# A change to a kernel

A Trainium2 kernel in raw Bass. Each change is traced through the code before it is run; then its result is given, and at the end why.

## The inputs

From the reference program:

~~~python
D_MODEL = 1024
BATCH = 1
SEQ = 1024
DEPTH = 1
DEC_BATCH = 1
DEC_SEQ = 256
PAST_LEN = 128
GRID_W = 64
WIN_H = 8
WIN_W = 16
NA_HEADS = 8
NA_HEAD_DIM = 64
D_NA = NA_HEADS * NA_HEAD_DIM
RWKV_HEADS = 8
RWKV_HEAD_DIM = 64
D_RWKV = RWKV_HEADS * RWKV_HEAD_DIM
DECAY_LORA = 64
ICLR_LORA = 64
GATE_LORA = 128
N_DIR = 2
D_FF = 4 * D_MODEL
N_BRANCH = 2
D_SHIFT = 3 * D_RWKV + N_DIR * DECAY_LORA + N_DIR * ICLR_LORA + GATE_LORA
D_IN = 3 * D_NA + D_SHIFT + N_BRANCH * D_MODEL
RMS_EPS = 1e-6
GN_EPS = 64e-5
kernel_name = 'hybrid_natten_rwkv7_encoder'
_drawn_inputs = setup_inputs
def setup_inputs(seed: int = 0) -> dict:
    key = jax.random.key(seed)
    ks = jax.random.split(key, 32)
    f32 = jnp.float32
    def nrm(k, shape, scale):
        return jax.random.normal(k, shape, f32) * scale
    return {
        'x_prompt': nrm(ks[0], (BATCH, SEQ, D_MODEL), 1.0),
        'x_sample': nrm(ks[1], (DEC_BATCH, DEC_SEQ, D_MODEL), 1.0),
        'w_in': nrm(ks[2], (DEPTH, D_MODEL, D_IN), D_MODEL ** -0.5),
        'b_gate': nrm(ks[3], (DEPTH, N_BRANCH * D_MODEL), 0.1),
        'rpb': nrm(ks[4], (DEPTH, NA_HEADS, 2 * WIN_H - 1, 2 * WIN_W - 1), 0.1),
        'mu_prev': jax.random.uniform(ks[5], (DEPTH, D_SHIFT), f32, 0.0, 0.5),
        'mu_next': jax.random.uniform(ks[6], (DEPTH, D_SHIFT), f32, 0.0, 0.5),
        'w0': jax.random.uniform(ks[7], (DEPTH, N_DIR, D_RWKV), f32, -6.0, -0.5),
        'w2': nrm(ks[8], (DEPTH, N_DIR, DECAY_LORA, D_RWKV), 0.1),
        'a0': nrm(ks[9], (DEPTH, N_DIR, D_RWKV), 0.1),
        'a2': nrm(ks[10], (DEPTH, N_DIR, ICLR_LORA, D_RWKV), 0.1),
        'g2': nrm(ks[11], (DEPTH, GATE_LORA, D_RWKV), GATE_LORA ** -0.5),
        'k_k': 0.85 + nrm(ks[12], (DEPTH, D_RWKV), 0.02),
        'k_a': 1.0 + nrm(ks[13], (DEPTH, D_RWKV), 0.02),
        'r_k': nrm(ks[14], (DEPTH, RWKV_HEADS, RWKV_HEAD_DIM), 0.1),
        'ln_w': 1.0 + nrm(ks[15], (DEPTH, D_RWKV), 0.02),
        'ln_b': nrm(ks[16], (DEPTH, D_RWKV), 0.02),
        'w_proj_a': nrm(ks[17], (DEPTH, D_NA, D_MODEL), D_NA ** -0.5),
        'w_proj_b': nrm(ks[18], (DEPTH, D_RWKV, D_MODEL), D_RWKV ** -0.5),
        'w_out': nrm(ks[19], (DEPTH, D_MODEL, D_MODEL), D_MODEL ** -0.5),
        'w_up': nrm(ks[20], (DEPTH, D_MODEL, D_FF), D_MODEL ** -0.5),
        'w_down': nrm(ks[21], (DEPTH, D_FF, D_MODEL), D_FF ** -0.5),
        'norm_pre_mix': 1.0 + nrm(ks[22], (DEPTH, D_MODEL), 0.02),
        'norm_post_mix': 1.0 + nrm(ks[23], (DEPTH, D_MODEL), 0.02),
        'norm_pre_ffn': 1.0 + nrm(ks[24], (DEPTH, D_MODEL), 0.02),
        'norm_post_ffn': 1.0 + nrm(ks[25], (DEPTH, D_MODEL), 0.02),
    }
def setup_inputs(seed=0):
    import zlib
    import numpy as np
    out = dict(_drawn_inputs(seed))
    spreads = {}
    factors = {'k_k': 10.674,
     'k_a': 3.349,
     'ln_w': 11.079,
     'ln_b': 12.224,
     'norm_post_mix': 10.631,
     'norm_pre_ffn': 39.087,
     'norm_post_ffn': 58.468,
     'rpb': 6.24}
    for name, (base, spread) in spreads.items():
        noise = np.random.default_rng([zlib.crc32(name.encode()), seed]).standard_normal(out[name].shape)
        drawn = base * np.exp(spread * noise) if base else spread * noise
        out[name] = __import__('jax').numpy.asarray(drawn.astype(out[name].dtype))
    for name, factor in factors.items():
        out[name] = (out[name] * factor).astype(out[name].dtype)
    return out
~~~

## The kernel

This version passes the check below. Parts that the changes do not touch are left out, as marked.

~~~python
import concourse.bass as bass
from concourse import mybir
from contextlib import ExitStack
import math
F32, F32R = mybir.dt.float32, mybir.dt.float32r
ACT = mybir.ActivationFunctionType
ALU = mybir.AluOpType
AX = mybir.AxisListType
P = 128
D = 1024
KD = D // P
TP, TS = 1024, 256
T = TP + TS
# ... lines 14 to 18 left out
HD = 64
CT = 4
D_SH = 1920
E_SH = D_SH // P
# ... lines 23 to 25 left out
C = 64
NC = T // C
NC_P = TP // C
BT = 256
NB = T // BT
NB_P = TP // BT
GR = BT // C
STEPS = CT * NB
HALF = GR // 2
PAIRS = STEPS * 2
P_BANK, U_BANK, GRAM_BANK, TOK_BANK = 4, 5, 6, 7
# ... lines 37 to 49 left out
CN_N = 544
CS_G = BT
# ... lines 52 to 58 stand in the diff
    return ap.to_broadcast([ap.shape[0], n])
def split_tiles(ctx, nc, name, shape):
    return [ctx.enter_context(nc.sbuf_tensor(f"{name}{part}", shape, mybir.dt.float32r))[
        tuple(slice(None) for _ in shape)] for part in ("h", "l")]
class Steps:
    def __init__(self, eng, sem, base=0):
        self.eng, self.sem, self.base, self.n = eng, sem, base, 0
# ... lines 66 to 90 left out
def scan_mixer(nc, lora, params, cn_scan, w_proj, ident, ones, mean, by_heads, by_row, sT, ob, regions, wb, wb_raw):
    with ExitStack() as ctx:
        sb = carve(nc, regions)
        sems = []
        def sem(n):
            sems.append(nc.alloc_semaphore("sc_" + n))
# ... lines 97 to 106 stand in the diff
        placed = slice(0, 32 * NG)
        PARTS = 512 // C
        EXTRA = (3, P_BANK, U_BANK)
        GATE_BANK = (TOK_BANK, GRAM_BANK, 3)
        wl = sb("sc_lora", [P, CT, 5, P])
# ... lines 112 to 118 stand in the diff
        kk = [sb(f"sc_kk{n}", [P, T]) for n in range(2)]
        kds = [sb(f"sc_kds{n}", [P, T]) for n in range(2)]
        y = [sb(f"sc_y{n}", [P, T]) for n in range(2)]
        sq, bv = (sb(f"sc_{n}", [P, T]) for n in ("sq", "bv"))
        VT = sb("sc_vt", [P, NC, C])
        GM = [sb(f"sc_gm{g}", [P, 2, 4, C]) for g in range(GR)]
        TK = [sb(f"sc_tk{g}", [P, 2, 2, C]) for g in range(GR)]
        XYS = [sb(f"sc_xy{h}", [P, HALF, 2, 2, C]) for h in range(2)]
        XY = [XYS[g // HALF][:, g % HALF, :, :, :] for g in range(GR)]
        AI, Q1, PT, UT = ([sb(f"sc_{n}{g}", [P, 2, C]) for g in range(GR)]
                          for n in ("ai", "q", "pt", "ut"))
        S = [sb(f"sc_s{n}", [P, 2, C]) for n in range(2)]
        kept = sb("sc_kept", [P, 2, C])
        ps = ctx.enter_context(nc.psum_tensor("sc_ps", [P, 8, 512], F32))
        units = lambda b, lo, n: ps[:, b, lo:lo + 2 * n].rearrange("p (u t) -> p u t", u=2)
        two_banks = lambda b: ps[:, b:b + 2, :].rearrange("p b t -> p (b t)")
        apart = lambda b, at: ps[:, b:b + 2, at:at + C]
        side_by_side = lambda b, at: two_banks(b)[:, at:at + 2 * C].rearrange("p (u t) -> p u t", u=2)
        Y_AT, X_AT = 0, 1
        level_bank = [g % HALF * 2 for g in range(GR)]
        q_out = [apart(b, C) for b in level_bank]
        x_out = [side_by_side(b, 512 - C) for b in level_bank]
# ... lines 141 to 160 stand in the diff
        p_ps, p_ready, u_ps, u_ready, s_ps, s_ready, y_ps, y_ready = (
            sem("p_ps"), sem("p"), sem("u_ps"), sem("u"), sem("s_ps"), sem("s"), sem("y_ps"), sem("y"))
# ... lines 163 to 172 left out
        heads = (slice(0, HD), slice(HD, P))
# ... lines 174 to 176 left out
        def chunk(u, g):
            at = (g if u == 0 else GR - 1 - g) * C
            return slice(at, at + C)
        def tokens(i, u, g):
            at = (i if u == 0 else NB - 1 - i) * BT + chunk(u, g).start
            return slice(at, at + C)
# ... lines 183 to 193 left out
        def first_use(i, g):
            return 2 * (i * GR + g) < NC
# ... lines 196 to 212 left out
        def _(sp):
            for ct in range(CT):
                sp.dma_start(wl[:, ct, :, :], lora[ct, :, :, :]).then_inc(lora_in[ct], 16)
                if ct == 0:
                    sp.dma_start(cs[:, :], cn_scan).then_inc(cs_in, 16)
            for j in range(2):
                sp.dma_start(wb_raw[j], w_proj[j, :, CT * P:2 * CT * P]).then_inc(wb_in[j], 16)
        @block.gpsimd
        def _(pool):
# ... lines 222 to 235 stand in the diff
                nc.gpsimd.tensor_tensor(k, fac[:, :, :], both_blocks(raw_k, i), ALU.mult).then_inc(icl_used, 1)
                pool.wait_ge(icl_used, q)
# ... lines 238 to 240 left out
                elif 2 * i == NB - 1:
                    own.mark(nc.gpsimd.tensor_tensor(kd[:, i * BT:(i + 1) * BT], k[:, 0, :], k[:, 1, :],
# ... lines 243 to 255 left out
                if q >= 2:
                    pool.wait_ge(y_ps, (q - 1) * GR)
                    pool.wait_ge(s_ready, (q - 1) * GR)
                for u in range(2):
                    at = (i if u == 0 else NB - 1 - i) * BT
                    au, ku, cu = (by_chunk(ap) for ap in (a[:, u, :], kk[ct % 2][:, at:at + BT], cum[:, u, :]))
# ... lines 262 to 264 left out
                    nc.gpsimd.tensor_copy(au[:, :, edge_at], ku[:, :, edge_at])
                nc.gpsimd.tensor_copy(edge[q % 2][:, :, 0], cum[:, 0, C - 1:BT:C])
# ... lines 267 to 273 stand in the diff
                own.wait()
                own.mark(nc.gpsimd.tensor_tensor(k, fac[:, :, :], both_blocks(sT[:, CT, :], 0), ALU.mult))
# ... lines 276 to 278 left out
                nc.gpsimd.tensor_tensor(r, both_blocks(sT[:, 0, :], 0), cum[:, :, :], ALU.mult)
# ... lines 280 to 282 left out
                pool.wait_ge(first_b, 2)
                nc.gpsimd.tensor_copy(edge[0][:, :, 1], cum[:, 1, BT - C::-C]).then_inc(arr_ready, 1)
# ... lines 285 to 323 left out
        def _(pe):
            def lora_products(q):
# ... lines 326 to 329 left out
                for n, slab in enumerate((E_WL, E_AL)):
                    for u in range(2):
                        at = (i if u == 0 else NB - 1 - i) * BT
                        last = nc.tensor.matmul(lora_out(n, u), wl[heads[u], ct, 2 * n + u, :],
# ... lines 334 to 374 stand in the diff
                last.then_inc(flip_ps, 1)
            def level_q(q, l, g):
                n = q * GR + g
                if l == 0:
                    pe.wait_ge(x1_ready, n + 1)
                    if n >= HALF:
                        pe.wait_ge(xy_ready, nth(q, 0, g) - HALF)
# ... lines 382 to 388 left out
            def level_xy(q, l, g):
                pe.wait_ge(q_ready, nth(q, l, g))
                if l == 0:
                    pe.wait_ge(flipped, q * 2 + g // HALF + 1)
# ... lines 393 to 403 left out
            def state_in(q, g):
                i, n = q % NB, q * GR + g
                pe.wait_ge(tok_ready, n + 1)
                pe.wait_ge(xy_ready, nth(q, LEVELS - 1, g))
                if n:
                    pe.wait_ge(s_ready, n)
                    pe.wait_ge(y_ready, n)
                for u in range(2):
                    for rows in heads:
                        last = nc.tensor.matmul(p_out[across(rows, u), u, :], GM[g][rows, u, 2, :],
                                                values(q, u, g)[rows, :], start=True, stop=fresh(i, u, g))
                for u in range(2):
# ... lines 416 to 422 stand in the diff
                n = q * GR + g
                pe.wait_ge(p_ready, n + 1)
                for u in range(2):
                    for rows in heads:
                        at = across(rows, u)
                        last = nc.tensor.matmul(u_out[rows, u, :], XY[g][at, Y_AT, u, :], PT[g][at, u, :],
                                                start=True, stop=True)
                last.then_inc(u_ps, 1)
            def state_out(q, g):
                i, n = q % NB, q * GR + g
                pe.wait_ge(u_ready, n + 1)
# ... lines 434 to 442 left out
            def outputs(q, g):
                i, n = q % NB, q * GR + g
                for u in range(2):
                    new = fresh(i, u, g)
                    for rows in heads:
                        nc.tensor.matmul(o_out[rows, u, :], values(q, u, g)[rows, :], GM[g][rows, u, 3, :],
                                         start=True, stop=False)
# ... lines 450 to 456 stand in the diff
                last.then_inc(y_ps, 1)
            def full(bank, lhsT, rhs, p, done):
                w = GROUPS[p][1]
                nc.tensor.matmul(ps[:, bank, 0:w], lhsT, rhs[:, piece(p)], start=True, stop=True
                                 ).then_inc(done, 1)
            def by_head(bank, sq, done):
# ... lines 463 to 465 left out
                last.then_inc(done, 1)
            def back(bank, norm, p, done):
                w = GROUPS[p][1]
                nc.tensor.matmul(ps[:, bank, 0:w], by_row[place(p), :], norm[place(p), in_piece(p)], start=True, stop=True
                                 ).then_inc(done, 1)
# ... lines 471 to 492 left out
            def side(t, spot):
                if t < 1:
                    return
                ct, i = side_step(t)
                if t % 2 == 0 and has_side(ct, i):
                    if spot == 0:
                        piece_out(ct, i, 0, TOK_BANK)
                    if spot == 1:
                        taken(ct, i, 1)
                    if spot == 2:
                        piece_out(ct, i, 2, GRAM_BANK)
                    if spot == 5:
                        piece_out(ct, i, 1, TOK_BANK)
                    if spot == 3:
                        taken(ct, i, 2)
                    if spot == 4:
                        taken(ct, i, 3)
                if t % 2 and i == 0 and ct + 1 < CT:
                    if spot == 5:
                        pe.wait_ge(sqk_ready, (ct + 2) * NG)
                        by_head(TOK_BANK, sq, ss_ps)
                    if spot == 4:
                        pe.wait_ge(nrm_ready, ct + 2)
                if t % 2 and i == 1 and ct > 0:
                    if spot == 2:
                        pe.wait_ge(sqy_ready, ct * NG)
                        by_head(GRAM_BANK, sq, var_ps)
                    if spot == 3:
                        pe.wait_ge(std_ready, ct)
# ... lines 522 to 525 left out
            pe.wait_ge(cs_in, 16)
            for p in range(NG):
# ... lines 528 to 536 stand in the diff
            pe.wait_ge(kk_ready, NG)
            pe.wait_ge(rk_ready, CT)
# ... lines 539 to 541 left out
            for t in range(PAIRS + 1):
                levels, inner, more = t < PAIRS, t > 0, t < PAIRS - 1
                q, ga = t // 2, t % 2 * HALF
                gb = ga + 1
                qs, sa = (t - 1) // 2, (t + 1) % 2 * HALF
                sb_ = sa + 1
                qa = (t + 1) // 2
                ahead = t % 2 == 1 and q + 2 < STEPS
                if levels:
# ... lines 551 to 556 stand in the diff
                    level_xy(q, 0, gb)
# ... lines 558 to 563 stand in the diff
                    lora_products(q + 2)
                if levels:
                    level_q(q, 1, ga)
                    level_q(q, 1, gb)
                if inner:
                    state_out(qs, sa)
                    outputs(qs, sa)
# ... lines 571 to 588 stand in the diff
                    level_xy(q, 2, ga)
# ... lines 590 to 618 stand in the diff
                if t + 1 < PAIRS:
                    flip(qa, sa)
                    flip(qa, sb_)
            c = CT - 1
            pe.wait_ge(y_ready, STEPS * GR)
            pe.wait_ge(s_ready, STEPS * GR)
# ... lines 625 to 647 left out
        def _(act):
# ... lines 649 to 677 left out
            def k_norm(ct, bank):
                act.wait_ge(ss_ps, ct + 1)
                nc.scalar.activation(norms[0][placed, :], ps[placed, bank, :], ACT.Sqrt,
                                     bias=params[placed, PM_EPS + 2:PM_EPS + 3]).then_inc(nrm_ready, 1)
            def y_std(ct, bank):
                act.wait_ge(var_ps, ct + 1)
                nc.scalar.activation(norms[1][placed, :], ps[placed, bank, :], ACT.Sqrt, scale=1.0 / HD,
# ... lines 685 to 696 stand in the diff
                    return
                act.wait_ge(s_ready, n)
                for u in range(2):
                    last = nc.scalar.activation(kept[:, u, :], S[n % 2][:, u, :], ACT.Copy,
                                                scale=edge[q % 2][:, g, u:u + 1])
                last.then_inc(kept_ready, 1)
            def flip_copy(q, h):
                act.wait_ge(flip_ps, q * GR + h * HALF + HALF)
                nc.scalar.activation(XYS[h][:, :, Y_AT, 1, :], flips_out, ACT.Copy).then_inc(flipped, 1)
            def level_copy(q, l, g):
                act.wait_ge(xy_ps, nth(q, l, g))
                if l < LEVELS - 1:
                    nc.scalar.activation(XY[g][:, :, :, :].rearrange("p n u t -> p n (u t)"), yx_out[g],
                                         ACT.Copy).then_inc(xy_ready, 1)
                else:
                    nc.scalar.activation(XY[g][:, Y_AT, :, :], y_out[g], ACT.Copy).then_inc(xy_ready, 1)
            def p_copy(q, g):
                act.wait_ge(p_ps, q * GR + g + 1)
# ... lines 715 to 727 stand in the diff
                token_copy(0, g)
            lora_tanh(1, 0)
# ... lines 730 to 733 left out
            for t in range(PAIRS + 1):
                levels, inner, more = t < PAIRS, t > 0, t < PAIRS - 1
                q, ga = t // 2, t % 2 * HALF
                gb = ga + 1
                qs, sa = (t - 1) // 2, (t + 1) % 2 * HALF
                sb_ = sa + 1
                qa = (t + 1) // 2
# ... lines 741 to 758 left out
                if levels:
                    level_copy(q, 1, ga)
                    level_copy(q, 1, gb)
                if late:
                    decays(q + 1, 0)
# ... lines 764 to 776 stand in the diff
                    y_square(ct - 1, 0)
                if squares_y and t % 2:
                    y_std(ct - 1, GRAM_BANK)
                if t % 2 and i == 0 and ct + 1 < CT:
                    k_norm(ct + 1, TOK_BANK)
                if levels:
                    level_copy(q, 3, ga)
                    level_copy(q, 3, gb)
                if squares_y and t % 2 == 0:
                    y_square(ct - 1, 2)
# ... lines 787 to 799 stand in the diff
                nc.scalar.activation(ob[0][:, ct, :], sT[:, ct, :], ACT.Copy).then_inc(ob_high, 1)
            c = CT - 1
# ... lines 802 to 809 left out
            for j in range(2):
                act.wait_ge(wb_in[j], 16)
                nc.scalar.activation(wb[j][0], wb_raw[j], ACT.Copy).then_inc(wbh_done, 1)
            for p in range(NG):
                act.wait_ge(out_ready, c * NG + p + 1)
                nc.scalar.activation(ob[0][:, c, piece(p)], sT[:, c, piece(p)], ACT.Copy).then_inc(ob_high, 1)
        @block.vector
        def _(dve):
# ... lines 818 to 822 left out
            def cumulate(q, u):
                way = slice(None) if u == 0 else slice(None, None, -1)
                dve.wait_ge(lw_ready, q + 1)
                if q:
                    dve.wait_ge(arr_ready, q)
# ... lines 828 to 842 stand in the diff
                                        eye.unsqueeze(1).to_broadcast([P, 2, C]), ALU.add
                                        ).then_inc(ai_ready, 1)
                dve.wait_ge(ai_ready, n + 1)
                nc.vector.tensor_tensor(XY[g][:, Y_AT, :, :], AI[g][:, :, :], first, ALU.mult
                                        ).then_inc(y1_ready, 1)
            def turn(q, g):
                n = q * GR + g
                dve.wait_ge(y1_ready, n + 1)
                nc.vector.transpose(XY[g][:, X_AT, :, :].rearrange("p u t -> p (u t)"),
                                    XY[g][:, Y_AT, :, :].rearrange("p u t -> p (u t)")).then_inc(x1_ready, 1)
            def state(q, g):
# ... lines 854 to 856 left out
                if all(new):
                    nc.vector.tensor_tensor(S[(n + 1) % 2][:, :, :], s_out,
                                            edge[q % 2][:, g, :].unsqueeze(2).to_broadcast([P, 2, C]),
                                            ALU.mult).then_inc(s_ready, 1)
# ... lines 861 to 869 left out
                last.then_inc(s_ready, 1)
            def inverse(ready, turn, norm, done):
                dve.wait_ge(ready, turn + 1)
                nc.vector.reciprocal(norm[placed, :], norm[placed, :]).then_inc(done, PARTS)
            def inverse_part(ready, turn, norm, done, k):
                dve.wait_ge(ready, turn + 1)
                part = slice(k * C, (k + 1) * C)
                nc.vector.reciprocal(norm[placed, part], norm[placed, part]).then_inc(done, 1)
# ... lines 878 to 888 left out
            def bonus_out(ct, p, bank):
                dve.wait_ge(bonus_ps, ct * NG + turn_of(ct, p) + 1)
                nc.vector.tensor_tensor(bv[:, piece(p)], sT[:, ct + 2 * CT, piece(p)],
                                        ps[:, bank, 0:GROUPS[p][1]], ALU.mult).then_inc(bv_ready, 1)
# ... lines 893 to 915 left out
            def side(t, p, bank):
                if t and t % 2 == 0:
                    ct, i = side_step(t)
                    piece_in(ct, i, p, bank)
# ... lines 920 to 945 left out
            def start_group(q, g):
# ... lines 947 to 953 stand in the diff
                for u in range(2):
                    at = (NB - 1) * BT * u
                    au, ku, cu = (by_chunk(ap) for ap in (a[:, u, :], kk[0][:, at:at + BT], cum[:, u, :]))
# ... lines 957 to 960 left out
                dve.wait_ge(first_b, 1)
                nc.vector.tensor_tensor(b, b, neg[:, :, :], ALU.mult).then_inc(first_b, 1)
# ... lines 963 to 969 left out
            dve.wait_ge(cs_in, 16)
# ... lines 971 to 986 left out
            for t in range(PAIRS + 1):
                levels, inner, more = t < PAIRS, t > 0, t < PAIRS - 1
                q, ga = t // 2, t % 2 * HALF
                gb = ga + 1
                qs, sa = (t - 1) // 2, (t + 1) % 2 * HALF
                sb_ = sa + 1
                qa = (t + 1) // 2
# ... lines 994 to 1048 left out
def front(nc, a, params, cn, ident, st, H, sT, bias, at_s, at_r, v_even, v_odd):
    E_QK, NDR, NX = 2 * CT, 2 * WIN_H - 1, 4
    with ExitStack() as ctx:
# ... lines 1052 to 1054 left out
        sem = lambda n: ctx.enter_context(nc.semaphore("fr_" + n))
# ... lines 1056 to 1068 left out
        ps = ctx.enter_context(nc.psum_tensor("fr_ps", [P, 8, 512], F32))
# ... lines 1070 to 1124 left out
        def _(act):
            def high_v(k):
                if k % 2 == 0:
                    act.wait_ge(wv_in[k // 2], 16)
                nc.scalar.activation(wv[0][:, k, :], wv_raw[:, k, :], ACT.Copy).then_inc(wv_high, 1)
            def evict_v(n):
                act.wait_ge(v_ps, n + 1)
                nc.scalar.activation(v_even[:, n, :], pv[n % 2], ACT.Copy).then_inc(v_ready, 1)
# ... lines 1133 to 1138 left out
            def normal(m):
# ... lines 1140 to 1142 left out
                nc.scalar.activation(xn[m % 2], xs[m % NX], ACT.Copy, scale=st[:, m, 2:3]).then_inc(xn_ready, 1)
# ... lines 1144 to 1164 left out
            for e in range(E_QK):
                for g, (t0, tn) in enumerate(GROUPS):
                    u = e * NG + g
                    act.wait_ge(gemm, u + 1)
                    nc.scalar.activation(qk[:, e, t0:t0 + tn], ps[:, u % 8, 0:tn], ACT.Copy).then_inc(qk_ready, 1)
# ... lines 1170 to 1265 left out
def attention(nc, params, w_in, bias, v_even, v_odd, ident, qk, oT, at_r, gate_w, gate_raw):
    ROWS = []
    for base, tokens in ((0, TP), (TP, TS)):
        rows = tokens // GRID_W
# ... lines 1270 to 1274 left out
    NB = 4
    assert NR % NB == 0
    NODD = (TP - GRID_W) // P
    heads = [slice(h * HD, (h + 1) * HD) for h in range(2)]
    with ExitStack() as ctx:
        zero = params[:, PM_ZERO:PM_ZERO + 1]
        put = lambda n, floats, shape: placed(nc, "at_" + n, at_r + 4 * (NODD * CT * P + floats), shape)
        sem = lambda n: ctx.enter_context(nc.semaphore("at_" + n))
# ... lines 1283 to 1302 left out
        def _(sp):
            for p in range(CT):
                if p >= 2:
                    sp.wait_ge(biased, (p - 1) * NR)
                for h in range(2):
                    sp.dma_start(bias_x[p % 2][heads[1 - h], :], bias[heads[h], p, 0:TURN]).then_inc(bx_in[p % 2], 16)
# ... lines 1309 to 1383 left out
        def _(act):
            def copied(n):
# ... lines 1386 to 1389 left out
                nc.scalar.activation(prT[j][:, 0:nk], t_ps[j][:, 0:nk], ACT.Copy).then_inc(turned_c, 1)
# ... lines 1391 to 1434 left out
def gates_and_shifted(nc, w_in, w_proj, params, H, sT, at_s, at_r, w, w_raw, gm_dram):
# ... lines 1436 to 1438 left out
    with ExitStack() as ctx:
        zero = params[:, PM_ZERO:PM_ZERO + 1]
        put = lambda n, floats, shape, kind=F32, base=at_r: placed(nc, "gp_" + n, base + 4 * floats, shape, kind)
        sem = lambda n: ctx.enter_context(nc.semaphore("gp_" + n))
# ... lines 1443 to 1447 left out
        ps = ctx.enter_context(nc.psum_tensor("gp_ps", [P, 8, 512], F32))
# ... lines 1449 to 1534 left out
        def _(act):
            for k in range(CT):
                nc.scalar.activation(o[0][:, k, :], o_raw[:, k, :], ACT.Copy).then_inc(oh_done, 1)
            act.wait_ge(wa_in, 16)
            for c in range(KD):
                nc.scalar.activation(wa[0][:, c, :], wa_raw[:, c, :], ACT.Copy).then_inc(wah_done, 1)
# ... lines 1541 to 1554 left out
            for i in range(E_SH):
# ... lines 1556 to 1562 left out
                if i == 4:
                    act.wait_ge(shifted, 3)
                    nc.scalar.activation(sT[:, E_GL, :], sT[:, E_GL, :], ACT.Sigmoid).then_inc(lora_done, 1)
                    nc.scalar.activation(sT[:, E_WL, :], sT[:, E_WL, :], ACT.Tanh).then_inc(lora_done, 1)
            act.wait_ge(lora_done, 2)
        @block.vector
        def _(dve):
# ... lines 1570 to 1592 left out
            for i, e in enumerate(ORDER):
                j = i % 2
                for region, (lo, hi) in enumerate(((0, TP), (TP, T))):
# ... lines 1596 to 1600 left out
                    nc.vector.scalar_tensor_tensor(
                        acc[j][:, lo + 1:hi], raw[j][:, lo:hi - 1], params[:, PM_MUP + e:PM_MUP + e + 1],
                        acc[j][:, lo + 1:hi], ALU.mult, ALU.add).then_inc(prev_added, 1)
# ... lines 1604 to 1607 left out
                nc.vector.tensor_copy(sT[:, e, TP - 1:T:TS], acc[j][:, TP - 1:T:TS]).then_inc(shifted, 1)
            dve.wait_ge(shifted, E_SH)
def merge_and_feed_forward(nc, a, params, ident, st, H, ob, wb, wb_raw, at_h, at_s, at_r, gm_dram, x1_dram, out):
    w_proj, w_out, gains, w_up, w_down = (a[n] for n in ("w_proj", "w_out", "gains", "w_up", "w_down"))
    with ExitStack() as ctx:
        zero = params[:, PM_ZERO:PM_ZERO + 1]
        sem = lambda n: ctx.enter_context(nc.semaphore("ff_" + n))
        ps = ctx.enter_context(nc.psum_tensor("ff_ps", [P, 8, 512], F32))
# ... lines 1616 to 1840 left out
        def _(act):
            for c in range(KD):
                if c + 2 < KD:
                    act.wait_ge(wb_in[(c + 2) % 4], (1 if c < 4 else 2) * 16)
                    nc.scalar.activation(wb[(c + 2) % 4][0], wb_raw[(c + 2) % 4], ACT.Copy).then_inc(wbh_done, 1)
# ... lines 1846 to 1855 left out
            for n in range(NT):
# ... lines 1857 to 1860 left out
                nc.scalar.activation(s[:, 1:2], s[:, 0:1], ACT.Sqrt, scale=1.0 / D, bias=eps).then_inc(rms1, 1)
# ... lines 1862 to 1864 left out
                nc.scalar.activation(s[:, 4:5], s[:, 3:4], ACT.Sqrt, scale=1.0 / D, bias=eps).then_inc(rms2, 1)
            def high_of(g, u):
# ... lines 1867 to 1873 left out
                nc.scalar.activation(G[0][:, m, t0:t0 + tn], sq[v % 2][:, 0:tn], ACT.Copy).then_inc(g_high, 1)
            for g in range(FG):
                for u in range(NU + 1):
                    if u < NU:
# ... lines 1878 to 1882 left out
                        nc.scalar.activation(rl[v % 2][:, 0:tn], ps[:, b, 0:tn], ACT.Relu).then_inc(relu, 1)
                    if u >= 1:
                        high_of(g, u - 1)
            for n in range(NT):
# ... lines 1887 to 1892 left out
                nc.scalar.activation(s[:, 7:8], s[:, 6:7], ACT.Sqrt, scale=1.0 / D, bias=eps).then_inc(rms, 1)
# ... lines 1894 to 1902 left out
        def _(dve):
# ... lines 1904 to 1961 left out
            def add(g, d):
# ... lines 1963 to 1966 left out
                if g:
                    dve.wait_ge(added, v - ND + 1)
                    nc.vector.tensor_tensor(own, own, ps[:, 4 + v % 4, :], ALU.add).then_inc(added, 1)
                else:
                    nc.vector.tensor_copy(own, ps[:, 4 + v % 4, :]).then_inc(added, 1)
# ... lines 1972 to 1975 left out
            def scale(n):
# ... lines 1977 to 2016 left out
def encoder(nc, a, out):
    dram = lambda n, s: nc.dram_tensor(n, s, F32).ap()
    x1_dram, gm_dram = dram("x1_dram", [T, D]), dram("gm_dram", [KD, P, 2, T])
    with ExitStack() as ctx:
        sb = lambda n, s: ctx.enter_context(nc.sbuf_tensor(n, s, F32))
# ... lines 2022 to 2030 left out
        sT = sb("sT", [P, E_SH, T])
# ... lines 2032 to 2051 left out
def host_constants():
    import numpy as np
    eye = np.eye(P, dtype=np.float32)
    heads = np.kron(np.eye(2, dtype=np.float32), np.ones((HD, HD), np.float32))
# ... lines 2056 to 2060 left out
    reset = np.ones(BT, np.float32)
    reset[::C] = 0
    one = np.eye(C, dtype=np.float32)
    i = np.arange(C)
    s, t = i[:, None], i[None, :]
    before = [s < t, s > t]
    joins = lambda d, b: ((s // b == t // b) & (s // (b // 2) != t // (b // 2)) & before[d]).astype(np.float32)
# ... lines 2068 to 2078 stand in the diff
    ok = (c[None, :] >= start[:, None]) & (c[None, :] < start[:, None] + WIN_W)
    cm = np.tile(np.where(ok, 0.0, NEG).astype(np.float32)[::-1], (2, 1))
    return cn.astype(np.float32), np.ascontiguousarray(cs), np.ascontiguousarray(cm)
def host_layout(a):
# ... lines 2083 to 2087 left out
    rows = lambda w: np.ascontiguousarray(
        w.reshape(w.shape[0] // P, P, w.shape[1]).transpose(1, 0, 2))
# ... lines 2090 to 2107 left out
    cn, cs, cm = host_constants()
# ... lines 2109 to 2131 left out
~~~

## The check

Each version is built for the chip and then run in the instruction-level simulator with its race detector on. The run must end, and the outputs must be finite and agree with the reference within bounds. A version can fail by a data race, a semaphore race, a deadlock, NaN or inf, wrong values, a read of memory that it has not written, or a refusal by the build. The simulator fills memory that was never written with NaN and refuses most reads of bytes that still belong to an earlier tile.

## Change 1, to the kernel above

~~~diff
--- before.py
+++ after.py
@@ -52,7 +52,7 @@
 CS_F = CS_G + 2 * 4 * C
 CS_L = CS_F + 2 * C
 CS_I = CS_L + LEVELS * 2 * C
-CS_N = CS_I + 2 * C
+CS_N = CS_I + C
 E_B0, E_G0 = 12, 27
 E_WL, E_AL, E_GL = 12, 13, 14
 def bcast(ap, n):
@@ -97,10 +97,10 @@
             return sems[-1]
         cs = sb("sc_cs", [P, CS_N])
         reset = cs[:, 0:BT]
-        gmask = cs[:, CS_G:CS_G + 2 * 4 * C]
+        gmask = cs[:, CS_G:CS_G + 2 * 4 * C].rearrange("p (u n t) -> p u n t", u=2, t=C)
         first = cs[:, CS_F:CS_F + 2 * C].rearrange("p (u t) -> p u t", u=2)
         joins = cs[:, CS_L:CS_L + LEVELS * 2 * C].rearrange("p (l t) -> p l t", l=LEVELS)
-        eye, neg_eye = cs[:, CS_I:CS_I + C], cs[:, CS_I + C:CS_I + 2 * C]
+        eye = cs[:, CS_I:CS_I + C]
         place = lambda p: slice(32 * p, 32 * p + 2)
         full_piece = lambda p: slice(min(GROUPS[p][0], T - 512), min(GROUPS[p][0], T - 512) + 512)
         in_piece = lambda p: slice(512 - GROUPS[p][1], 512)
@@ -112,7 +112,14 @@
         k1a, half_bias = sb("sc_k1a", [P, CT]), sb("sc_hb", [P, CT, 4])
         rk_ones = sb("sc_rk", [P, CT, P])
         norms = [sb(f"sc_n{n}", [P, 512]) for n in range(2)]
-        AR = [sb(f"sc_ar{n}", [P, 4, 2, BT]) for n in range(2)]
+        planes = sb("sc_planes", [P, 5, 2, BT])
+        BK = [sb(f"sc_bk{n}", [P, 2, 2, BT]) for n in range(2)]
+        EYE_AT = 2
+        A_AT = (0, EYE_AT + 1)
+        AR = [[planes[:, A_AT[j] + n, :, :] for n in range(2)] + [BK[j][:, n, :, :] for n in range(2)]
+              for j in range(2)]
+        moving = [planes[:, 0:3, :, :], planes[:, EYE_AT:EYE_AT + 3, :, :]]
+        a_at, eye_col = (0, C), (2 * C, 0)
         edge = [sb(f"sc_edge{n}", [P, GR, 2]) for n in range(2)]
         lw, cum, neg, icl, fac = (sb(f"sc_{n}", [P, 2, BT]) for n in ("lw", "cum", "neg", "icl", "fac"))
         by_chunk = lambda ap: ap.rearrange("p (n t) -> p n t", t=C)
@@ -141,20 +148,24 @@
         y_out = [side_by_side(b, 512 - 4 * C) for b in level_bank]
         yx_out = [two_banks(b)[:, 512 - 4 * C:512 + 2 * C].rearrange("p (n t) -> p n t", n=2)[:, :, 0:2 * C]
                   for b in level_bank]
-        flips_out = ps[:, GRAM_BANK, 0:HALF * C].rearrange("p (g t) -> p g t", g=HALF)
-        flip_out = [ps[:, GRAM_BANK, g % HALF * C:(g % HALF + 1) * C] for g in range(GR)]
+        flips_out = ps[:, U_BANK, 4 * C:6 * C].rearrange("p (g t) -> p g t", g=HALF)
+        flip_out = [flips_out[:, g % HALF, :] for g in range(GR)]
         p_out, u_out = apart(P_BANK, 0), apart(P_BANK, C)
         o_out, s_out = units(P_BANK, 2 * C, C), units(U_BANK, 2 * C, C)
-        gram_out, tok_out = units(GRAM_BANK, 0, 4 * C), units(TOK_BANK, 0, 3 * C)
+        pair_out = ps[:, GRAM_BANK:TOK_BANK + 1, :]
+        by_way = pair_out[:, :, 0:6 * C].rearrange("p m (u t) -> p u m t", u=2)
+        gram_of = lambda j, m: by_way[:, :, m, a_at[j]:a_at[j] + 2 * C].rearrange("p u (n t) -> p u n t", t=C)
+        tokens_of = lambda j: by_way[:, :, :, eye_col[j]:eye_col[j] + C]
+        v_out = pair_out[:, 1, 6 * C:8 * C].rearrange("p (u t) -> p u t", u=2)
         lora_out = lambda n, u: ps[:, TOK_BANK if u else GRAM_BANK, n * BT:(n + 1) * BT]
         cs_in, lora_in, scaled = sem("cs_in"), [sem(f"lora_in{c}") for c in range(CT)], sem("scaled")
         z_ps, tw_ready, ta_ready, lw_ready, icl_ready, cum_ready = (
             sem("z_ps"), sem("tw"), sem("ta"), sem("lw"), sem("icl"), sem("cum"))
         neg_ready, exps_ready, prep_own, arr_ready, icl_used = (
             sem("neg"), sem("exps"), sem("prep_own"), sem("arr"), sem("icl_used"))
-        first_b = sem("first_b")
-        gram, masked, ai_ready, y1_ready, tok_ps, tok_ready = (
-            sem("gram"), sem("masked"), sem("ai"), sem("y1"), sem("tok_ps"), sem("tok"))
+        first_b, eye_ready = sem("first_b"), sem("eye")
+        gram, gram_k, masked, ai_ready, y1_ready, tok_ready = (
+            sem("gram"), sem("gram_k"), sem("masked"), sem("ai"), sem("y1"), sem("tok"))
         first_ready, x1_ready, q_ps, q_ready, xy_ps, xy_ready = (
             sem("first"), sem("x1"), sem("q_ps"), sem("q"), sem("xy_ps"), sem("xy"))
         kept_ready, flip_ps, flipped = sem("kept"), sem("flip_ps"), sem("flipped")
@@ -222,14 +233,14 @@
             own = Steps(pool, prep_own)
             def prepare(q):
                 ct, i = divmod(q, NB)
-                a, r, b, k = (AR[q % 2][:, n, :, :] for n in range(4))
+                a, r, b, k = AR[q % 2]
                 raw_r, raw_k = sT[:, ct, :], sT[:, ct + CT, :]
                 pool.wait_ge(icl_ready, q + 1)
                 pool.wait_ge(cum_ready, 2 * q + 2)
                 own.mark(nc.gpsimd.tensor_scalar(fac[:, :, :], icl[:, :, :], col(ct, K_A), k1a[:, ct:ct + 1],
                                                  ALU.mult, ALU.add))
                 if q >= 2:
-                    pool.wait_ge(tok_ps, (q - 1) * GR)
+                    pool.wait_ge(gram_k, (q - 1) * GR)
                 pool.wait_ge(kk_ready, (ct + 1) * NG)
                 own.mark(nc.gpsimd.tensor_tensor(b, both_blocks(kk[ct % 2][:, :], i), icl[:, :, :], ALU.mult))
                 own.wait()
@@ -267,7 +278,7 @@
                 nc.gpsimd.tensor_copy(edge[q % 2][:, :, 1], cum[:, 1, BT - C::-C])
                 nc.gpsimd.tensor_tensor(r, both_blocks(raw_r, i), cum[:, :, :], ALU.mult).then_inc(arr_ready, 1)
             def prepare_first():
-                r, b, k = (AR[0][:, n, :, :] for n in (1, 2, 3))
+                a, r, b, k = AR[0]
                 pool.wait_ge(icl_ready, 1)
                 own.mark(nc.gpsimd.tensor_scalar(fac[:, :, :], icl[:, :, :], col(0, K_A), k1a[:, 0:1],
                                                  ALU.mult, ALU.add))
@@ -334,41 +345,30 @@
                                                 sT[heads[u], slab, at:at + BT],
                                                 start=True, stop=True)
                 last.then_inc(z_ps, 1)
-            def gram_products(q, g):
-                n = q * GR + g
+            def arrays_by_token(q, g):
+                ct, i = divmod(q, NB)
+                n, j = q * GR + g, q % 2
                 pe.wait_ge(arr_ready, q + 1)
                 if n:
                     pe.wait_ge(masked, n)
-                x = AR[q % 2]
-                for u in range(2):
-                    for m, lhs in enumerate((2, 3)):
+                    pe.wait_ge(tok_ready, n)
+                for m, done in enumerate((gram, gram_k)):
+                    if m == 1 and first_use(i, g):
+                        for u in range(2):
+                            for rows in heads:
+                                nc.tensor.matmul(v_out[rows, u, :], sT[rows, ct + 2 * CT, tokens(i, u, g)],
+                                                 eye[rows, :], start=True, stop=True)
+                    for u in range(2):
                         for rows in heads:
                             last = nc.tensor.matmul(
-                                gram_out[rows, u, m * 2 * C:(m + 1) * 2 * C], x[rows, lhs, u, chunk(u, g)],
-                                x[rows, 0:2, u, chunk(u, g)], start=True, stop=True)
-                last.then_inc(gram, 1)
-            def by_token(q, g):
-                ct, i = divmod(q, NB)
-                n = q * GR + g
-                if n:
-                    pe.wait_ge(tok_ready, n)
-                x = AR[q % 2]
-                for u in range(2):
-                    for rows in heads:
-                        nc.tensor.matmul(tok_out[rows, u, 0:C], x[rows, 2, u, chunk(u, g)],
-                                         neg_eye[rows, :], start=True, stop=True)
-                    for rows in heads:
-                        last = nc.tensor.matmul(tok_out[rows, u, C:2 * C], x[rows, 3, u, chunk(u, g)],
-                                                eye[rows, :], start=True, stop=True)
-                    if first_use(i, g):
-                        for rows in heads:
-                            last = nc.tensor.matmul(tok_out[rows, u, 2 * C:3 * C],
-                                                    sT[rows, ct + 2 * CT, tokens(i, u, g)],
-                                                    eye[rows, :], start=True, stop=True)
-                last.then_inc(tok_ps, 1)
+                                by_way[rows, u, m, :], BK[j][rows, m, u, chunk(u, g)],
+                                moving[j][rows, :, u, chunk(u, g)], start=True, stop=True)
+                    last.then_inc(done, 1)
             def flip(q, g):
                 pe.wait_ge(x1_ready, q * GR + g + 1)
-                pe.wait_ge(masked, q * GR + g // HALF * HALF + HALF)
+                done = (q * 2 + g // HALF - 1) * HALF
+                if done > 0:
+                    pe.wait_ge(s_ready, done)
                 for rows in heads:
                     last = nc.tensor.matmul(flip_out[g][across(rows, 1), :], XY[g][rows, X_AT, 1, :], eye[rows, :],
                                             start=True, stop=True)
@@ -416,7 +416,7 @@
                     if not fresh(i, u, g):
                         for rows in heads:
                             last = nc.tensor.matmul(p_out[across(rows, u), u, :],
-                                                    AR[q % 2][rows, 0, u, chunk(u, g)],
+                                                    AR[q % 2][0][rows, u, chunk(u, g)],
                                                     S[n % 2][rows, u, :], start=False, stop=True)
                 last.then_inc(p_ps, 1)
             def solved(q, g):
@@ -450,7 +450,7 @@
                     if not new:
                         for rows in heads:
                             nc.tensor.matmul(o_out[rows, u, :], S[n % 2][rows, u, :],
-                                             AR[q % 2][rows, 1, u, chunk(u, g)], start=False, stop=False)
+                                             AR[q % 2][1][rows, u, chunk(u, g)], start=False, stop=False)
                     for rows in heads:
                         last = nc.tensor.matmul(o_out[rows, u, :], UT[g][rows, u, :], GM[g][rows, u, 1, :],
                                                 start=False, stop=True)
@@ -528,9 +528,9 @@
                 back(p, norms[0], p, rnb_ps)
             pe.wait_ge(nrm_ready, 1)
             pe.wait_ge(ta_ready, 1)
+            pe.wait_ge(eye_ready, 1)
             for g in range(HALF):
-                gram_products(0, g)
-                by_token(0, g)
+                arrays_by_token(0, g)
             pe.wait_ge(masked, HALF)
             pe.wait_ge(tok_ready, HALF)
             lora_products(1)
@@ -551,6 +551,7 @@
                     level_q(q, 0, ga)
                     level_q(q, 0, gb)
                 if inner:
+                    pe.wait_ge(flipped, min(t + 1, PAIRS))
                     state_in(qs, sa)
                 if levels:
                     level_xy(q, 0, ga)
@@ -558,6 +559,7 @@
                 if inner:
                     solved(qs, sa)
                 if levels:
+                    pe.wait_ge(masked, q * GR + gb + 1)
                     pe.wait_ge(tok_ready, q * GR + gb + 1)
                 side(t, 0)
                 if ahead:
@@ -571,18 +573,16 @@
                 if levels:
                     level_xy(q, 1, ga)
                     level_xy(q, 1, gb)
+                side(t, 1)
                 if ahead:
                     pe.wait_ge(ta_ready, q + 3)
                 if more:
-                    gram_products(qa, sa)
+                    arrays_by_token(qa, sa)
                 if inner:
                     state_in(qs, sb_)
                 if levels:
                     level_q(q, 2, ga)
                     level_q(q, 2, gb)
-                side(t, 1)
-                if more:
-                    by_token(qa, sa)
                 if inner:
                     solved(qs, sb_)
                 if levels:
@@ -590,29 +590,26 @@
                     level_xy(q, 2, gb)
                 if inner:
                     state_out(qs, sb_)
-                if more:
-                    pe.wait_ge(masked, qa * GR + sa + 1)
-                side(t, 2)
-                if more:
-                    pe.wait_ge(tok_ready, qa * GR + sa + 1)
-                side(t, 5)
                 if levels:
                     level_q(q, 3, ga)
                     level_q(q, 3, gb)
+                if more:
+                    pe.wait_ge(masked, qa * GR + sa + 1)
+                    pe.wait_ge(tok_ready, qa * GR + sa + 1)
+                side(t, 2)
+                side(t, 5)
                 if inner:
                     outputs(qs, sb_)
-                side(t, 3)
-                if more:
-                    gram_products(qa, sb_)
                 if levels:
                     level_xy(q, 3, ga)
                     level_xy(q, 3, gb)
+                side(t, 3)
+                side(t, 4)
+                if more:
+                    arrays_by_token(qa, sb_)
                 if levels:
                     level_q(q, 4, ga)
                     level_q(q, 4, gb)
-                side(t, 4)
-                if more:
-                    by_token(qa, sb_)
                 if levels:
                     level_xy(q, 4, ga)
                     level_xy(q, 4, gb)
@@ -685,12 +682,12 @@
                                      bias=params[placed, PM_EPS + 1:PM_EPS + 2]).then_inc(std_ready, 1)
             def token_copy(q, g):
                 n = q * GR + g
-                act.wait_ge(tok_ps, n + 1)
+                act.wait_ge(gram_k, n + 1)
+                act.wait_ge(masked, n + 1)
                 if first_use(q % NB, g):
                     lo, hi = slot(q, 0, g), slot(q, 1, g)
-                    nc.scalar.activation(VT[:, lo:hi + 1:hi - lo, :], tok_out[:, :, 2 * C:3 * C], ACT.Copy)
-                nc.scalar.activation(TK[g][:, :, :, :].rearrange("p u n t -> p u (n t)"), tok_out[:, :, 0:2 * C],
-                                     ACT.Copy).then_inc(tok_ready, 1)
+                    nc.scalar.activation(VT[:, lo:hi + 1:hi - lo, :], v_out, ACT.Copy)
+                nc.scalar.activation(TK[g][:, :, :, :], tokens_of(q % 2), ACT.Copy).then_inc(tok_ready, 1)
             def keep(q, g):
                 i, n = q % NB, q * GR + g
                 if fresh(i, 0, g) and fresh(i, 1, g):
@@ -715,13 +712,16 @@
                 nc.scalar.activation(PT[g][:, :, :], p_out, ACT.Copy).then_inc(p_ready, 1)
             def u_copy(q, g):
                 act.wait_ge(u_ps, q * GR + g + 1)
-                nc.scalar.activation(UT[g][:, :, :], u_out, ACT.Copy).then_inc(u_ready, 1)
+                nc.scalar.activation(UT[g][:, :, :], u_out, ACT.Copy, scale=-1.0).then_inc(u_ready, 1)
             for p in range(NG):
                 k_square(0, p)
             k_norm(0, 3)
             act.wait_ge(scaled, 2)
             lora_tanh(0, 0)
             lora_tanh(0, 1)
+            act.wait_ge(cs_in, 16)
+            nc.scalar.activation(by_chunk(planes[:, EYE_AT, :, :].rearrange("p u t -> p (u t)")),
+                                 eye.unsqueeze(1).to_broadcast([P, 2 * BT // C, C]), ACT.Copy).then_inc(eye_ready, 1)
             decays(0, 0)
             decays(0, 1)
             for g in range(HALF):
@@ -764,13 +764,13 @@
                 if inner:
                     p_copy(qs, sb_)
                     keep(qs, sb_)
-                if more:
-                    token_copy(qa, sa)
                 if inner:
                     u_copy(qs, sb_)
                 if levels:
                     level_copy(q, 2, ga)
                     level_copy(q, 2, gb)
+                if more:
+                    token_copy(qa, sa)
                 if late:
                     decays(q + 1, 1)
                 if squares_y and t % 2 == 0:
@@ -787,13 +787,13 @@
                 if squares_k:
                     for p in range(NG):
                         k_square(ct + 1, p)
-                if more:
-                    token_copy(qa, sb_)
                 if levels:
                     level_copy(q, 4, ga)
                     level_copy(q, 4, gb)
                 if t + 1 < PAIRS:
                     flip_copy(qa, sa // HALF)
+                if more:
+                    token_copy(qa, sb_)
             def high_half(ct):
                 act.wait_ge(out_ready, (ct + 1) * NG)
                 act.wait_ge(arr_ready, STEPS)
@@ -828,15 +828,13 @@
                 nc.vector.tensor_tensor_scan(cum[:, u, way], reset, lw[:, u, way], 0.0,
                                              ALU.mult, ALU.add).then_inc(cum_ready, 1)
             def mask(q, g):
-                dve.wait_ge(first_ready, q * GR + g + 1)
-                nc.vector.tensor_tensor(GM[g][:, :, 1:4, :], gram_out[:, :, C:4 * C].rearrange("p u (n t) -> p u n t", t=C),
-                                        gmask.rearrange("p (u n t) -> p u n t", u=2, t=C)[:, :, 1:4, :], ALU.mult
+                dve.wait_ge(gram_k, q * GR + g + 1)
+                nc.vector.tensor_tensor(GM[g][:, :, 2:4, :], gram_of(q % 2, 1), gmask[:, :, 2:4, :], ALU.mult
                                         ).then_inc(masked, 1)
             def begin(q, g):
                 n = q * GR + g
                 dve.wait_ge(gram, n + 1)
-                nc.vector.tensor_tensor(GM[g][:, :, 0, :], gram_out[:, :, 0:C],
-                                        gmask.rearrange("p (u n t) -> p u n t", u=2, t=C)[:, :, 0, :], ALU.mult
+                nc.vector.tensor_tensor(GM[g][:, :, 0:2, :], gram_of(q % 2, 0), gmask[:, :, 0:2, :], ALU.mult
                                         ).then_inc(first_ready, 1)
                 dve.wait_ge(first_ready, n + 1)
                 nc.vector.tensor_tensor(AI[g][:, :, :], GM[g][:, :, 0, :],
@@ -947,7 +945,7 @@
                 begin(q, g)
                 turn(q, g)
             def first_arrays():
-                a, b = (AR[0][:, n, :, :] for n in (0, 2))
+                a, b = AR[0][0], AR[0][2]
                 dve.wait_ge(kk_ready, NG)
                 nc.vector.tensor_tensor(b, both_blocks(kk[0][:, :], 0), icl[:, :, :], ALU.mult).then_inc(first_b, 1)
                 dve.wait_ge(exps_ready, 1)
@@ -2068,11 +2066,11 @@
     parts = [np.broadcast_to(reset, (C, BT))]
     for d in range(2):
         strict, incl = before[d].astype(np.float32), (before[d] | (s == t)).astype(np.float32)
-        parts += [-strict, -incl, strict, incl]
+        parts += [-strict, incl, strict, incl]
     parts += [joins(d, 2) + one for d in range(2)]
     for l in range(LEVELS):
         parts += [joins(d, 4 << l).T + one for d in range(2)]
-    parts += [one, -one]
+    parts += [one]
     cs = np.tile(np.concatenate(parts, axis=1), (2, 1)).astype(np.float32)
     c = np.arange(GRID_W)
     start = np.clip(c - WIN_W // 2, 0, GRID_W - WIN_W)
~~~

### Trace

1. Inventory.
 - Constants: `CS_N` shrinks by C. `neg_eye` is dropped and `gmask` becomes four-dimensional.
 - SBUF: `planes` [P,5,2,256] and `BK` replace `AR`. `AR[j]` becomes a list of slices.
 - PSUM: the flips move from bank 6 to bank 5 columns 256:384. Gram and token products share banks 6 and 7, with `v_out` in bank 7 columns 384:512.
 - Semaphores: `tok_ps` goes; `eye_ready` and `gram_k` arrive. The pool guard uses `gram_k`.
 - PE: `arrays_by_token` replaces two functions, `flip` changes its wait, a `flipped` wait is added, and side spots and waits move.
 - ACT: `token_copy` waits on `masked` and is moved, `u_copy` takes scale -1, and the eye plane is filled.
 - DVE: `mask` takes entries 2:4 and `begin` takes 0:2.
 - Host: mask signs change and `-one` goes.

2. Host width. Parts give 256 + 2·4·64 + 2·64 + LEVELS·2·64 + 64, which equals `CS_I + C`. The `cs` DMA matches, provided no left-out line names `neg_eye`.

3. Layout for j=0: `planes[:, 0:3]` is a, r, eye. `a_at`=0 and `eye_col`=128 select columns 0:128 and 128:192. For j=1, planes 2:5 are eye, a, r, with `a_at`=64 and `eye_col`=0. `A_AT[1]`=3 puts a and r in planes 3 and 4. Both agree. Each output is 64 partitions by 192 columns; two directions take 384 columns and `v_out` takes 384:512, so each matmul stays in one bank. `gram_of(j,0)` gives b·a and b·r for GM 0:2; `gram_of(j,1)` gives k·a and k·r for GM 2:4. `tokens_of` is [P,u,m,C], which is TK's shape.

4. Signs. Before: GM1 was -incl, TK's b part was negated, and UT was +U. Now GM1 uses incl, TK holds +b, and `scale=-1.0` gives UT=-U. The product UT·GM1 is unchanged. The printed `outputs` uses UT once. The lines of `state_out` are left out, but a UT·TK product there keeps its sign too. GM0 keeps -strict for AI.

5. Eye plane. ACT waits `cs_in` 16, writes eight chunks of 64 ([P,8,C] to [P,8,C]) and increments `eye_ready`. PE waits for it before the first array. `eye` repeats on both 64-partition halves, so `moving[j][rows,:,u,chunk]` has an identity in each chunk. No later writer touches plane 2.

6. Does a flip in bank 5 break an accumulation there? A start=True matmul clears the bank's bits in its quadrants, as the Trainium skill's PSUM page states. Flips are issued after `level_xy(q,4,gb)`. The p groups open and close inside one `state_in` call, and o groups are in bank 4. MATMULs run in program order, so no flip falls between them. The s group belongs to `state_out`, a separate call.

7. Does a flip collide with readers of bank 5? At the end of trip t, the flip is of pair t+1, so `done`=2t. The states of pair t-1 bring `s_ready` to 2t. For t=5 it is 10: groups 8 and 9 are done, and their p and u copies came before. At t=0 `done`=0 and no inner work exists. The setup flips at t=-1 need bank 5 idle. `EXTRA` names bank 5, but lines 539 to 541 and the DVE setup are left out, so this remains open.

8. Can PE overwrite bank 5 while ACT copies the flip? Trip t waits `flipped`≥t+1 before `state_in`. Setup provides 1 and the end of trip 0 provides 2, so t=1 is met. At the last trip `min` holds it at PAIRS, the total. No later flip is needed, so no cycle arises.

9. Banks 6 and 7. `gram` fires after bank 6 is written; DVE `begin` reads bank 6 while PE writes bank 7. `gram_k` releases `mask` on bank 7. `token_copy` waits both `gram_k` and `masked` n+1, so its read of both banks follows both DVE reads. The next arrays wait `masked` n and `tok_ready` n. For n=1, DVE must run mask(0,0) before begin(0,1); the old gram wait required the same order.

10. Flip lost its `masked` wait. Does `state_in` read GM entry 2 too early? It waits `tok_ready` n+1, which ACT increments only after `masked` n+1. That chain covers entries 2 and 3, and DVE waited `first_ready` for entries 0 and 1.

11. `begin` now writes GM entry 1 earlier. For slot sa, `outputs(qs,sa)` precedes `arrays_by_token(qa,sa)` on PE, and `gram` completes after it. For sb, `outputs(qs,sb_)` also precedes the arrays. TK is safe the same way, since both `state_out` calls come first.

12. Pool reuse. At q=2, `gram_k`≥4 means all four groups of step 0 have read b and k. Later writes to a and r also wait `y_ps`≥4.

13. Side work, even t. Piece 0 goes to bank 7 after `masked` and `tok_ready` of gb. `taken(ct,i,1)` precedes the arrays of sa. Piece 2 in bank 6 and piece 1 in bank 7 follow both waits for sa, and taken 2 and 3 precede the arrays of sb. On odd t, `by_head` results are awaited through `nrm_ready` and `std_ready` before those arrays. LoRA products in banks 6 and 7 are followed by `ta_ready` q+3. Bank conflicts are closed here.

14. Does the earlier `taken` wait make a cycle? PE formerly issued the gram products of sa before spot 1, and those of sb before spot 4. If DVE did `begin` before the matching `piece_in`, the two would block. DVE's loop, lines 994 to 1048, is left out and has no hunk. Pieces are issued well before the arrays, so an order with `piece_in` first is natural, but nothing printed proves it.

15. ACT order. `token_copy(qa,sa)` now follows `level_copy` 2. PE's `level_q` 3 needs only that level copy and precedes PE's `tok_ready` wait. The old PE waited `masked` of sa before `level_q` 3, so mask cannot depend on level 3. `k_norm` and `y_std` come after this token copy, matching PE spots 5 and 2, and before `level_copy` 3, whose matmuls are later on PE. The last `token_copy(qa,sb_)` follows `flip_copy`, which needs only `x1_ready` and `s_ready`. The old flip waited mask(sb), so that mask falls in the same trip. No cycle appears.

16. Space. `AR` used 4096 floats; the new buffers use 4608, and `cs` gives back 64. Growth is 1792 bytes a partition. The regions are left out, so no total can be formed.

17. Legality. ACT and DVE read PSUM in fp32 with at most three free dimensions. DVE has one PSUM input per instruction. GpSimd touches only SBUF.

18. Weighing. No printed line gives a fault. The riskiest new access is the flip into bank 5, closed in steady state by `pe.wait_ge(s_ready, done)` and by the `flipped` wait before `state_in`. What remains is the unseen DVE order against `taken`, the setup use of bank 5, and region space. The forecast is a pass, with deadlock the likeliest alternative.

Verdict before the run: it passes the check (chance of passing: 69 in 100).

### Result

The version passed the check. It also gave the right result on a Trainium2 chip.

## Why change 1 passed

A near version failed with a data race:

~~~text
PsumBankConflict: PSUM bank conflict (core 0): Activation READ(sc_ps) and the earlier DVE READ(sc_ps) both use PSUM bank 7, partitions 0-31, and nothing orders them: the earlier instruction is DVE instruction #607 and engine Activation is only synchronized with DVE instructions through #598.
Prior Instruction I-20631 : DVE TensorTensor wait:S[sc_gram_k]>=1 out=[dt.float32@sc_gm0_7732_set+128:[[512, 128], [256, 2], [1, 128]]] in=[dt.float32@sc_ps_set+3584:[[4096, 128], [192, 2], [1, 128]], dt.float32@sc_cs_7706_set+384:[[1600, 128], [256, 2], [1, 128]]] op=AluOpType.mult  update:S[sc_masked]++1
[cut]
~~~

From that version to this one (the hunks that bear on the fault; 9 others are left out):

~~~diff
--- before.py
+++ after.py
@@ -682,4 +684,5 @@
                 n = q * GR + g
                 act.wait_ge(gram_k, n + 1)
+                act.wait_ge(masked, n + 1)
                 if first_use(q % NB, g):
                     lo, hi = slot(q, 0, g), slot(q, 1, g)
~~~

The easiest place to break is bank 7, which now holds both the k products that `mask` reads on DVE and the columns that `token_copy` reads on ACT. Both become readable at the same `gram_k` increment. The near version had only `act.wait_ge(gram_k, n + 1)` before ACT's reads. The message names DVE #607, a TensorTensor with `wait:S[sc_gram_k]>=1` reading `sc_ps` at 3584 = 7·512 and updating `sc_masked`. That is `mask(0, 0)`, while ACT was synchronized with DVE only through #598. The ACT instruction is not printed; likely it is the first bank 7 read in `token_copy(0, 0)`, the copy of `v_out` into `VT`.

This version adds `act.wait_ge(masked, n + 1)`, so the ACT reads follow the DVE read. `begin` reads bank 6 earlier on DVE and waits `first_ready` before going on, so bank 6 is covered too. The next arrays wait `masked` and `tok_ready`.

The rule comes from the message and from the Trainium skill's PSUM page: two engines on one bank and quadrant collide, reads against reads included.

The flips now sit in bank 5, held by `pe.wait_ge(s_ready, done)` and by the `flipped` wait. Removing either was not run.

The trace in hindsight. The forecast was right. Step 9 decided it: `token_copy` waits both `gram_k` and `masked` n+1, the order that the near version lacked. Step 18 ranked the flip into bank 5 as riskier, but the near run failed on the bank 7 reads.

The counts recompute: 2t for `s_ready` (10 at t=5), columns 384:512 for `v_out`, 4096 against 4608 floats, and 1792 bytes of growth.

Steps 7, 14 and 16 left doubts on unprinted lines: setup use of bank 5, DVE order against `taken`, and region space. The simulator pass settles them for the build and the simulated run. Steps 2 and 4 also leaned on left-out lines.

To carry over. When a change puts results for two reading engines into one PSUM bank behind a single completion semaphore, check that one reader also waits on the other's increment, since two reads of a bank and quadrant also conflict.
